# A change to a kernel

A Trainium2 kernel in Tile. Each change is traced through the code before it is run; then its result is given, and at the end why.

## The inputs

From the reference program:

~~~python
D_MODEL = 1024
BATCH = 1
SEQ = 1024
DEPTH = 2
N_MIXERS = 2
CONV_EXPAND = 2
CONV_WIDTH = D_MODEL * CONV_EXPAND
CONV_K = 3
HEAD_DIM = 64
HEADS_PER_GROUP = D_MODEL // HEAD_DIM
DILATED_GROUPS = ((128, 1), (512, 4), (2048, 16))
N_GROUPS = len(DILATED_GROUPS)
ATTN_WIDTH = HEADS_PER_GROUP * HEAD_DIM
QKV_COLS = N_GROUPS * 3 * ATTN_WIDTH
BLOCK = 128
N_BUCKETS = 32
MAX_DISTANCE = 2048
EPS = 1e-6
N_CONV_LAYERS = (DEPTH + 1) // 2
N_ATTN_LAYERS = DEPTH // 2
kernel_name = "hybrid_shortconv_dilated_attn_trunk"
_drawn_inputs = setup_inputs
def setup_inputs(seed: int = 0) -> dict:
    key = jax.random.key(seed)
    ks = jax.random.split(key, 12)
    f32 = jnp.float32
    nc, na = N_CONV_LAYERS, N_ATTN_LAYERS
    x = jax.random.normal(ks[0], (BATCH, SEQ, D_MODEL), f32)
    conv_norm = 1.0 + 0.1 * jax.random.normal(ks[1], (nc, D_MODEL), f32)
    conv_w_in = jax.random.normal(ks[2], (nc, D_MODEL, 4 * CONV_WIDTH), f32) * D_MODEL ** -0.5
    conv_w = jax.random.normal(ks[3], (nc, CONV_K, CONV_WIDTH), f32) * CONV_K ** -0.5
    conv_w_out = jax.random.normal(ks[4], (nc, CONV_WIDTH, D_MODEL), f32) * CONV_WIDTH ** -0.5
    attn_norm = 1.0 + 0.1 * jax.random.normal(ks[5], (na, D_MODEL), f32)
    attn_w_in = jax.random.normal(ks[6], (na, D_MODEL, QKV_COLS + ATTN_WIDTH), f32) * D_MODEL ** -0.5
    attn_q_gain = 1.0 + 0.1 * jax.random.normal(ks[7], (na, N_GROUPS, HEAD_DIM), f32)
    attn_k_gain = 1.0 + 0.1 * jax.random.normal(ks[8], (na, N_GROUPS, HEAD_DIM), f32)
    attn_w_out = jax.random.normal(ks[9], (na, ATTN_WIDTH, D_MODEL), f32) * ATTN_WIDTH ** -0.5
    rel_bias = 0.5 * jax.random.normal(ks[10], (N_BUCKETS, N_GROUPS * HEADS_PER_GROUP), f32)
    return {"x": x, "conv_norm": conv_norm, "conv_w_in": conv_w_in, "conv_w": conv_w,
            "conv_w_out": conv_w_out, "attn_norm": attn_norm, "attn_w_in": attn_w_in,
            "attn_q_gain": attn_q_gain, "attn_k_gain": attn_k_gain, "attn_w_out": attn_w_out,
            "rel_bias": rel_bias}
def setup_inputs(seed=0):
    import zlib
    import numpy as np
    out = dict(_drawn_inputs(seed))
    spreads = {}
    factors = {'attn_norm': 4.017, 'attn_q_gain': 8.0, 'attn_k_gain': 8.0}
    for name, (base, spread) in spreads.items():
        noise = np.random.default_rng([zlib.crc32(name.encode()), seed]).standard_normal(out[name].shape)
        drawn = base * np.exp(spread * noise) if base else spread * noise
        out[name] = __import__('jax').numpy.asarray(drawn.astype(out[name].dtype))
    for name, factor in factors.items():
        out[name] = (out[name] * factor).astype(out[name].dtype)
    return out
~~~

## The kernel

This version passes the check below. Parts that the changes do not touch are left out, as marked.

~~~python
import math
from contextlib import ExitStack
import numpy as np
import concourse.bass as bass
import concourse.tile as tile
from concourse import mybir
from concourse._compat import with_exitstack
F32 = mybir.dt.float32
F32R = mybir.dt.float32r
I32 = mybir.dt.int32
AF = mybir.ActivationFunctionType
OP = mybir.AluOpType
AX = mybir.AxisListType
PSUM = bass.MemoryType.PSUM
DRAM = bass.MemoryType.DRAM
P = 128
D = 1024
S = 1024
KT = D // P
HALF = 512
PAD = 64
E = 2048
NE = E // P
H = 16
HP = H // 2
G = 3
# ... lines 27 to 29 left out
def trunk(ctx: ExitStack, tc: tile.TileContext, a, out):
    nc = tc.nc
    consts = ctx.enter_context(tc.tile_pool(name="consts", bufs=1))
    dram = ctx.enter_context(tc.tile_pool(name="dram", bufs=1, space=DRAM))
    even = ctx.enter_context(tc.tile_pool(name="even", bufs=1, side="right"))
    nc.gpsimd.memset(even.tile([P, 8], F32, name="even"), 0.0)
    later = []
    def const(name, shape):
        t = consts.tile(shape, F32, name=name)
        later.append((t, name))
# ... lines 40 to 43 left out
    def raw_row(src):
        raw = wp.tile([P, 1024], F32, name="wraw", tag="wraw", bufs=2)
# ... lines 46 to 59 left out
    ident = const("ident", [P, P])
    cw = const("conv_w", [P, NE, 3])
# ... lines 62 to 73 left out
    sqacc = consts.tile([P, S], F32, name="sqacc")
# ... lines 75 to 77 left out
    def stats(hf, pool, tmp):
        h4 = slice(4 * hf, 4 * hf + 4)
        ps = pool.tile([P, HALF], F32, name="st", tag="st")
# ... lines 81 to 83 left out
    def spread(hf, src, pool):
        cs = slice(hf * HALF, hf * HALF + HALF)
        pb = pool.tile([P, HALF], F32, name="st", tag="st")
        for j in range(4):
            b = hf * 4 + j
            nc.tensor.transpose(pb[:, j * P:(j + 1) * P], src[:, b:b + 1].to_broadcast([P, P]), ident)
# ... lines 90 to 97 left out
    x1d = dram.tile([KT, P, S], F32, name="x1d")
# ... lines 99 to 102 left out
    qkd = dram.tile([HP, G, 2, P, S], F32, name="qkd")
    vd = dram.tile([HP, G, P, S], F32, name="vd")
    zd = dram.tile([HP, P, S], F32, name="zd")
    nld = dram.tile([HP, 2, S * 4], F32, name="nld")
    fd = dram.tile([HP, G, 2, S], F32, name="fd")
    ydc = dram.tile([2, NE, P, HALF], F32, name="ydc")
    def half(hf):
        return slice(hf * HALF, hf * HALF + HALF)
    with tc.tile_pool(name="wq", bufs=1) as wq, tc.tile_pool(name="sle", bufs=1) as sle, \
            tc.tile_pool(name="sl", bufs=1) as sl, \
            tc.tile_pool(name="fp", bufs=1, side="right") as fp, \
            tc.tile_pool(name="pp", bufs=3, space=PSUM) as pp, tc.tile_pool(name="cps", bufs=4, space=PSUM) as cps, tc.tile_pool(name="cst", bufs=1, space=PSUM) as cst:
        R2 = sqacc
        B, X = {}, {}
# ... lines 117 to 119 left out
        def ftile():
            t = fp.tile([P, HALF], F32, name="f", tag="f", bufs=12)
            return t
        def gtile():
            t = cp.tile([P, HALF], F32, name="g", tag="g", bufs=3)
            return t
        def raw_w(src, parts=1):
            t = wq.tile([P, 1024], F32, name="wr", tag="wr", bufs=2)
            for c in range(parts):
                cs = slice(c * 1024 // parts, (c + 1) * 1024 // parts)
                nc.sync.dma_start(t[:, cs], src[:, cs])
            return t
        def split_w(src):
            t = wq.tile([P, 2, HALF], F32R, name="ws", tag="ws", bufs=8)
# ... lines 134 to 136 left out
        def load_x(hf):
            for kt in range(KT):
                xt = X[hf, kt] = ftile()
                if kt % 4 == 0:
                    B[kt // 4, hf] = block("abfg"[2 * hf + kt // 4])
# ... lines 142 to 144 left out
                hi, lo = (B[kt // 4, hf][:, kt % 4, i] for i in range(2))
                nc.scalar.activation(hi, xt, AF.Copy, scale=g1[:, kt:kt + 1])
                nc.vector.scalar_tensor_tensor(lo, xt, g1[:, kt:kt + 1], hi.bitcast(F32), op0=OP.mult,
                                               op1=OP.subtract)
                if hf == kt == 0:
                    W[0] = [split_w(r0[:, :HALF])]
                if hf == 0 and kt == 1:
                    W[0].append(split_w(r0[:, HALF:]))
                if hf == 1:
                    square(0, kt)
        def square(hf, kt):
            cs = slice(hf * HALF, hf * HALF + HALF)
# ... lines 157 to 162 left out
        def mixed(T):
# ... lines 164 to 167 left out
            def put(n, i, t):
                if i == 0:
                    T[n] = block(" dcef"[n])
                nc.scalar.activation(T[n][:, i, 0], t, AF.Copy)
                nc.vector.tensor_tensor(T[n][:, i, 1], t, T[n][:, i, 0].bitcast(F32), op=OP.subtract)
            fourth = []
            for i in range(4):
# ... lines 175 to 177 left out
                put(1, i, a12)
                nc.vector.scalar_tensor_tensor(a22, a22, g1[:, i + 4:i + 5], a12, op0=OP.mult, op1=OP.subtract)
                put(2, i, a22)
                nc.vector.scalar_tensor_tensor(a11, a11, ng1[:, i:i + 1], a22, op0=OP.mult, op1=OP.add)
                put(3, i, a11)
                nc.vector.scalar_tensor_tensor(a21, a21, g1[:, i + 4:i + 5], a22, op0=OP.mult, op1=OP.subtract)
                fourth.append(a21)
                yield
            for i in range(4):
                put(4, i, fourth[i])
            yield
        rts = {}
        def row_stats(hf):
            cs = slice(hf * HALF, hf * HALF + HALF)
            ps = cst.tile([P, HALF], F32, name="st", tag="st")
# ... lines 193 to 196 left out
        def row_spread(hf):
            cs = slice(hf * HALF, hf * HALF + HALF)
            rt = rts[hf]
            pb = cst.tile([P, HALF], F32, name="st", tag="st")
            for j in range(4):
                nc.tensor.transpose(pb[:, j * P:(j + 1) * P], rt[:, j:j + 1].to_broadcast([P, P]), ident)
            nc.scalar.activation(R[:, cs], pb, AF.Copy)
            nc.scalar.activation(R2[:, cs], R[:, cs], AF.Square)
        def tables(v):
# ... lines 206 to 210 left out
            def use():
                pv = cst.tile([P, HALF], F32, name="st", tag="st")
# ... lines 213 to 222 left out
        def prepare(s1_, s2_):
            w = {}
            r1, r2 = raw_w(s1_, 2), raw_w(s2_, 2)
            lo_, up_ = slice(0, HALF), slice(HALF, 1024)
            def mix(x, y, op):
                t = wq.tile([P, HALF], F32, name="sr", tag="sr", bufs=3)
# ... lines 229 to 234 left out
            s1 = mix(r2[:, lo_], r2[:, up_], OP.add)
            s2 = mix(s1, r1[:, lo_], OP.subtract)
# ... lines 237 to 240 left out
            s3 = mix(r1[:, lo_], r2[:, lo_], OP.subtract)
# ... lines 242 to 245 left out
            s4 = mix(r1[:, up_], s2, OP.subtract)
            w[3] = split_w(s4)
            yield w
        def product(ps, w, b, new, end):
            for k in range(4):
                ws = slice(k * P, k * P + P)
                nc.tensor.matmul(ps, w[:, 0, ws], b[:, k, 0], start=new and k == 0, stop=False,
                                 skip_group_check=not new)
                nc.tensor.matmul(ps, w[:, 0, ws], b[:, k, 1], start=False, stop=False, skip_group_check=not new)
                nc.tensor.matmul(ps, w[:, 1, ws], b[:, k, 0], start=False, stop=end and k == 3,
                                 skip_group_check=not new)
# ... lines 257 to 263 left out
        def strassen(sources, pair, between, made):
# ... lines 265 to 267 left out
            for n in range(len(sources)):
                now = pair(n, w[n])
                nxt = prepare(*sources[n + 1]) if n + 1 < len(sources) else iter(())
                for at, (name, who) in enumerate(((1, now), (2, now), (4, last), (6, now), (5, now), (3, last), (7, now))):
# ... lines 272 to 274 left out
                    got = next(nxt, None)
                    if got is not None and len(w) == n + 1:
                        w.append(got)
# ... lines 278 to 280 left out
        with tc.tile_pool(name="rp", bufs=1, side="right") as rp, tc.tile_pool(name="cp", bufs=2, side="right") as cp, \
                tc.manual_schedule(engines={mybir.EngineType.PE}):
            R = rp.tile([P, S], F32, name="R")
            rel = cp.tile([33, G * H], F32, name="rel", tag="rel", bufs=1)
            VB, US, TS, SZ = {}, {}, {}, {}
            def vb_of(e):
                if e not in VB:
                    VB[e] = cp.tile([P, 2 + S], F32, name="vb", tag="vb")
                    nc.gpsimd.memset(VB[e][:, 0:2], 0.0)
                return VB[e]
            def gate_z(e, hf, z):
                nc.scalar.activation(z, z, AF.Silu)
                nc.gpsimd.tensor_tensor(z, z, R[:, half(hf)], op=OP.mult)
                SZ[e, hf] = z
            def taps(e, hf):
                t = gtile()
                o, vb = hf * HALF, VB[e]
                nc.scalar.activation(t, vb[:, o:o + HALF], AF.Copy, scale=cw[:, e, 0:1])
                nc.vector.scalar_tensor_tensor(t, vb[:, o + 1:o + 1 + HALF], cw[:, e, 1:2], t, op0=OP.mult, op1=OP.add)
                nc.vector.scalar_tensor_tensor(t, vb[:, o + 2:o + 2 + HALF], cw[:, e, 2:3], t, op0=OP.mult, op1=OP.add)
                TS[e, hf] = t
            def close(e, hf, b):
                t = TS[e, hf]
                nc.vector.tensor_tensor(t, b, t, op=OP.mult)
                nc.gpsimd.tensor_tensor(t, t, SZ[e, hf], op=OP.mult)
                nc.gpsimd.dma_start(ydc[hf, e], t)
            W = {}
            def products(k, hf, pool=cps):
                ps = pool.tile([P, HALF], F32, name="pp", tag="pp")
                for kt in range(KT):
                    w, b = W[k][kt // 4], B[kt // 4, hf]
                    ws = slice(kt % 4 * P, kt % 4 * P + P)
# ... lines 313 to 316 left out
            def evac(e, k, hf, ps):
                cs = half(hf)
# ... lines 319 to 327 left out
                else:
                    taps(e, hf)
                    close(e, hf, ps)
            def plain_w(e, k, parts):
                r = raw_w(a["conv_w_in"][e, k], parts)
                W[k] = [split_w(r[:, :HALF]), split_w(r[:, HALF:])]
            with tc.manual_schedule(engines={mybir.EngineType.Activation}):
                ps, T = {}, {}
                mix = mixed(T)
# ... lines 337 to 343 left out
                ps[2, 0] = products(2, 0)
                ps[0, 1] = products(0, 1)
                row_stats(0)
                for kt in range(KT):
                    square(1, kt)
                plain_w(0, 3, 2)
                ps[1, 1] = products(1, 1, pp)
                ps[2, 1] = products(2, 1, pp)
                row_spread(0)
                row_stats(1)
                for k in range(3):
                    evac(0, k, 0, ps[k, 0])
                next(mix)
                ps[3, 0] = products(3, 0, pp)
                row_spread(1)
                for k in range(3):
# ... lines 360 to 372 stand in the diff
                def p1():
                    v["x"] = pp.tile([P, HALF], F32, name="pp", tag="pp")
                    product(v["x"], w[1], B[0, 0], True, True)
                    v["m1"] = copied(v["x"])
                def p2():
                    z = cps.tile([P, HALF], F32, name="pp", tag="pp")
                    product(z, w[2], B[1, 0], True, True)
                    c11 = added(z, v["m1"])
                    if pr == 0:
                        nc.gpsimd.tensor_tensor(c11, c11, R2[:, half(0)], op=OP.mult)
                        US[e, 0] = c11
                    else:
                        nc.gpsimd.tensor_tensor(c11, c11, R[:, half(0)], op=OP.mult)
                        gate_z(e, 0, c11)
                def p6():
                    product(v["x"], w[6], T[2], False, True)
# ... lines 389 to 395 left out
                def p4():
                    product(v["x"], w[4], T[4], False, True)
                    if pr == 0:
                        nc.vector.tensor_tensor(vb_of(e)[:, 2:2 + HALF], v["x"], US[e, 0], op=OP.mult)
                        taps(e, 0)
                    else:
                        close(e, 0, v["x"])
                def p3():
                    product(v["z"], w[3], B[1, 1], False, True)
                    c12 = added(v["z"], v["u2"])
                    if pr == 0:
                        nc.gpsimd.tensor_tensor(c12, c12, R2[:, half(1)], op=OP.mult)
                        nc.vector.tensor_tensor(vb_of(e)[:, 2 + HALF:2 + S], v["c22"], c12, op=OP.mult)
                        taps(e, 1)
                    else:
                        nc.gpsimd.tensor_tensor(c12, c12, R[:, half(1)], op=OP.mult)
# ... lines 412 to 415 left out
            def between(n, at):
                e, pr = pairs[n]
                if at or pr:
# ... lines 419 to 425 left out
            strassen([[a["conv_w_in"][e, 2 * pr + i] for i in range(2)] for e, pr in pairs], pair, between,
                     lambda: next(mix))
        with tc.tile_pool(name="ev", bufs=1, side="right", reuse_waits="tile") as ev, tc.tile_pool(name="xb", bufs=1, side="right", reuse_waits="tile") as xb, \
                tc.tile_pool(name="sm", bufs=2, side="right", reuse_waits="tile") as sm, \
# ... lines 430 to 433 left out
            Y, part = {}, {}
            def parts_of(dst, i, src, scale=None):
                hi, lo = dst[:, i, 0], dst[:, i, 1]
                if scale is None:
                    nc.scalar.activation(hi, src, AF.Copy)
                    nc.vector.tensor_tensor(lo, src, hi.bitcast(F32), op=OP.subtract)
                else:
                    nc.scalar.activation(hi, src, AF.Copy, scale=scale)
                    nc.vector.scalar_tensor_tensor(lo, src, scale, hi.bitcast(F32), op0=OP.mult, op1=OP.subtract)
# ... lines 443 to 451 left out
            def x1_tile(hf, kt):
                t = ftile()
                nc.sync.dma_start(t, x1d[kt, :, half(hf)])
                return t
            B, T, V1, V3 = {}, {}, {}, {}
            WO, ps = {}, {}
            def chunk(hf, dt, q):
# ... lines 459 to 461 left out
                for k in range(4):
                    ws = slice(k * P, k * P + P)
# ... lines 464 to 466 left out
            def row(hf, dt):
                cs = half(hf)
# ... lines 469 to 474 left out
                if hf == 0:
                    if i == 0:
                        B[dt // 4, 0] = block("ef"[dt // 4])
                    parts_of(B[dt // 4, 0], i, x1, g2[:, dt:dt + 1])
# ... lines 479 to 512 left out
            for hf in range(2):
# ... lines 514 to 518 left out
                for n, dt in enumerate(order):
# ... lines 520 to 536 left out
            pairs = []
            for m in range(12):
                pairs += [("qk",) + units[2 * m], ("qk",) + units[2 * m + 1]]
                pairs += [("z", 2 * (m // 3 - 1))] if m in (3, 6) else []
                pairs += [("v", 2 * m)]
            pairs += [("z", 4), ("z", 6)]
# ... lines 543 to 553 left out
            def out_tile(which):
                return spare()[:, 2 * S + which * S:3 * S + which * S]
            due = {}
            def pair(n, w):
                p = pairs[n]
                kind = p[0]
                v, u = {}, {}
                def got(col, hf, t, ps=None):
                    cs = half(hf)
                    if kind == "qk":
# ... lines 564 to 566 left out
                        if "st" not in u:
                            u["st"] = sm.tile([P, 2, 32], F32, name="st", tag="st")
                        sq = ftile()
                        nc.scalar.activation(sq, t, AF.Square)
                        nc.vector.tensor_reduce(out=u["st"][:, col, hf * 16:(hf + 1) * 16],
                                                in_=sq.rearrange("p (c q) -> p c q", q=32), op=OP.add, axis=AX.X,
                                                apply_transpose=True)
                    elif kind == "v":
                        vt = spare()[:, col * S:col * S + S]
# ... lines 576 to 598 left out
                def norm():
                    pst = cst.tile([P, HALF], F32, name="st", tag="st")
                    nc.tensor.matmul(pst[:, :64], swap, u["st"].rearrange("p w c -> p (w c)"), start=True, stop=True)
# ... lines 602 to 632 left out
                def turn(col, q):
                    hp, g = units[p[1] + col]
                    vt = spare()[:, col * S + q * HALF:col * S + q * HALF + HALF]
# ... lines 636 to 638 left out
                    if q:
                        to = vd[hp, g].rearrange("(x q) (a f) -> a q x f", q=32, a=4)
                        for a in range(4):
                            nc.gpsimd.dma_start(to[a], o[32 * a:32 * a + 32].rearrange("q (x f) -> q x f", x=4))
# ... lines 643 to 647 left out
                def p1():
                    v["x"] = pp.tile([P, HALF], F32, name="pp", tag="pp")
                    product(v["x"], w[1], B[0, 0], True, True)
                    v["m1"] = copied(v["x"])
                def p2():
                    z = cps.tile([P, HALF], F32, name="pp", tag="pp")
                    product(z, w[2], B[1, 0], True, True)
# ... lines 655 to 667 left out
                def p3():
                    product(v["z"], w[3], B[1, 1], False, True)
# ... lines 670 to 693 left out
            def lower(i):
                if i == 0:
                    B[1, 1] = block("b")
                parts_of(B[1, 1], i, x1_tile(1, i + 4), g2[:, i + 4:i + 5])
            rest = {0: [(third, 0), (third, 1)], 1: [(third, 2)], 2: [(third, 3)], 3: [(fourth, 0), (fourth, 1)],
                    4: [(fourth, 2)], 5: [(fourth, 3), (lower, 0)], 6: [(lower, 1), (lower, 2)], 7: [(lower, 3)]}
            strassen([sources(p) for p in pairs], pair, between, lambda: None)
            for n in range(len(pairs), len(pairs) + 2):
                for at in range(7):
                    for f in due.pop((n, at), ()):
                        f()
    wp = ctx.enter_context(tc.tile_pool(name="wp", bufs=4, reuse_waits="tile"))
    with tc.tile_pool(name="sp", bufs=1, space=PSUM) as sp, tc.tile_pool(name="ptp", bufs=2, space=PSUM) as ptp, \
            tc.tile_pool(name="opp", bufs=2, space=PSUM) as opp, tc.tile_pool(name="pp1", bufs=1, space=PSUM) as pp1, \
            tc.tile_pool(name="sm", bufs=2, reuse_waits="tile") as sm, \
            tc.tile_pool(name="fbp", bufs=2, reuse_waits="tile") as fbp, \
            tc.tile_pool(name="ap", bufs=2, reuse_waits="tile") as ap, \
            tc.manual_schedule(engines={getattr(mybir.EngineType, e)
                                        for e in ("PE", "DVE", "Activation", "Pool", "SP")}):
# ... lines 713 to 719 stand in the diff
            for i in range(2):
                nc.sync.dma_start(QK[hp, g][i], qkd[hp, g, i])
        def load_z(hp):
            SZ[hp] = ap.tile([P, S], F32, name="sz", tag="sz", bufs=2)
            nc.sync.dma_start(SZ[hp], zd[hp])
        def load_v(hp, g):
            VS[hp, g] = ap.tile([P, P, 8], F32, name="V", tag="V", bufs=3)
# ... lines 727 to 732 stand in the diff
        turns = [0]
        def scores():
            turns[0] += 1
            return banks[turns[0] % 3]
        O = {}
        flip = [0]
        def copy(dst, src, s):
            flip[0] += 1
            if s == 0 and (flip[0] % 4 == 1 or flip[0] < 44):
                nc.vector.tensor_copy(dst, src)
            else:
                nc.scalar.activation(dst, src, AF.Copy)
        def attention(hp, g):
            u = {}
            lo, up = slice(0, 64), slice(64, 128)
            def prefetch():
                bt = []
                sk, w = ((sk0, 384), (sk1, 384), (sk2, 256))[g]
                for s in range(2):
                    b0 = ap.tile([P, 256], F32, name="bt", tag="bt", bufs=6)
                    rows = sk[2 * hp + s, 127:127 + P * w].rearrange("(i m) -> i m", m=w)
                    if g == 2:
# ... lines 755 to 761 stand in the diff
                u["nl"] = sm.tile([P, 8, 4], F32, name="nl", tag="nl", bufs=4)
# ... lines 763 to 769 stand in the diff
                    q, k = QK[hp, g]
                    ps = [scores() for _ in range(2)]
                    todo = []
                    flat = [t.rearrange("p a b -> p (a b)") for t in ps]
                    for n, j in enumerate(js) if g == 2 else ():
                        for h in range(2):
                            cols = slice((8 * h + j) * 64, (8 * h + j) * 64 + 64)
                            for s, hs in enumerate((lo, up)):
                                nc.tensor.matmul(flat[s][64 * h:64 * h + 64, n * 64:n * 64 + 64], q[hs, cols],
                                                 k[hs, cols], start=True, stop=True)
# ... lines 780 to 807 stand in the diff
                            exps.append((x, nm, L))
                            nc.vector.tensor_tensor_reduce(out=x, in0=flat[s][:, cols],
                                                           in1=u["bt"][s][:, bs], op0=OP.add, op1=OP.min, scale=-1.0,
                                                           scalar=3e38, accum_out=nm)
# ... lines 812 to 847 stand in the diff
                if g == 2:
# ... lines 849 to 855 stand in the diff
                else:
                    nc.gpsimd.dma_start(nld[hp, 1].rearrange("(n s f) -> s n f", n=2, f=16),
                                        u["nl"].rearrange("p (n c) e -> p n (c e)", n=2))
            def fetch_others(g):
                if g == 0:
                    ml[hp] = sm.tile([P, 2, 8, 4], F32, name="ml", tag="ml", bufs=2)
                for a, hs in enumerate((lo, up)):
                    nc.gpsimd.dma_start(ml[hp][hs, g].rearrange("p r e -> p (r e)"),
                                        nld[hp, g].rearrange("(i a k) -> a i k", a=2, k=32)[a])
            def weights():
                mls = ml[hp].rearrange("p g r e -> p r g e")
                nm = u["nl"][:, :, 0:2]
                f = sm.tile([P, 8, 3, 2], F32, name="f", tag="f", bufs=1)
                mx = sm.tile([P, 8, 1, 2], F32, name="mx", tag="mx", bufs=1)
                nc.vector.tensor_tensor(mx[:, :, 0], mls[:, :, 0, 0:2], mls[:, :, 1, 0:2], op=OP.min)
                nc.vector.tensor_tensor(mx[:, :, 0], mx[:, :, 0], nm, op=OP.min)
                nc.vector.tensor_tensor(f[:, :, 0:2], mx.to_broadcast([P, 8, 2, 2]), mls[:, :, :, 0:2], op=OP.subtract)
                nc.vector.tensor_tensor(f[:, :, 2], mx[:, :, 0], nm, op=OP.subtract)
                behind.append(lambda: nc.scalar.activation(f, f, AF.Exp))
                u["f"] = f, mx
            def shares():
                mls = ml[hp].rearrange("p g r e -> p r g e")
                L = u["nl"][:, :, 2:4]
                f, mx = u["f"]
                den = sm.tile([P, 8, 3, 2], F32, name="den", tag="den", bufs=1)
                fo = u["fo"] = sm.tile([P, 3, 2, 8], F32, name="fo", tag="fo", bufs=1)
# ... lines 882 to 887 left out
            def store_shares():
                for a, hs in enumerate((lo, up)):
                    nc.gpsimd.dma_start(fd[hp].rearrange("w s (i a r) -> a i w s r", a=2, r=8)[a], u["fo"][hs])
            def spread(w):
                fb = u["fb", w] = fbp.tile([P, S], F32, name="fb", tag="fb") if w else sqacc
                for s, hs in enumerate((lo, up)):
                    nc.gpsimd.dma_start(fb[hs], fd[hp, w, s][None, :].to_broadcast([64, S]))
            def scale(w):
                nc.vector.tensor_tensor(O[hp, w], O[hp, w], u["fb", w], op=OP.mult)
            def add(w):
                nc.gpsimd.tensor_tensor(O[hp, 1], O[hp, 1], O[hp, w], op=OP.add)
            def gate():
                nc.vector.tensor_tensor(SZ[hp], O[hp, 1], SZ[hp], op=OP.mult)
            def high():
                y2[hp] = parts_tile()
                nc.scalar.activation(y2[hp][:, 0], SZ[hp], AF.Copy)
            def low():
                nc.vector.tensor_tensor(y2[hp][:, 1], SZ[hp], y2[hp][:, 0].bitcast(F32), op=OP.subtract)
            def wide():
                for w in (2, 1, 0):
                    t = u["wide", w] = ap.tile([P, S], F32, name="qk", tag="qk", bufs=6)
# ... lines 909 to 914 left out
            def spread_last(hf):
                b0, b1, b2 = (scores().rearrange("p a b -> p (a b)") for _ in range(3))
                for w in (2, 1):
                    for r in range(8):
                        for a, b in enumerate((b0, b1)):
                            hs = slice(64 * a + 32 * hf, 64 * a + 32 * hf + 32)
                            nc.tensor.transpose(b.rearrange("p (w i r) -> p w r i", w=2, r=8)[:, w - 1, r],
                                                u["wide", w][hs, r * P:r * P + P], ident[hs, hs])
                mine = ident.rearrange("p (a h i) -> p h a i", a=2, h=2)[:, hf]
# ... lines 924 to 927 left out
                for w in (2, 1):
                    u["fb", w] = [b.rearrange("p (w i r) -> p w i r", w=2, r=8)[:, w - 1] for b in (b0, b1)]
            def last(hf, i):
                h, z = half(hf), SZ[hp][:, half(hf)]
                if i == 0:
                    for w in (2, 1):
                        for a, b in enumerate(u["fb", w]):
                            o = O[hp, w][:, h].rearrange("p (i a r) -> p a i r", a=2, r=8)[:, a]
                            nc.vector.tensor_tensor(o, o, b, op=OP.mult)
                    nc.vector.tensor_tensor(O[hp, 0][:, h], O[hp, 0][:, h], u["fb", 0], op=OP.mult)
                elif i == 1:
                    for w in (2, 0):
                        nc.vector.tensor_tensor(O[hp, 1][:, h], O[hp, 1][:, h], O[hp, w][:, h], op=OP.add)
                    nc.vector.tensor_tensor(z, O[hp, 1][:, h], z, op=OP.mult)
                    if hf == 0:
                        y2[hp] = [ap.tile([P, S], F32R, name="qk", tag="qk", bufs=6) for _ in range(2)]
                    nc.scalar.activation(y2[hp][0][:, h], z, AF.Copy)
                else:
                    nc.vector.tensor_tensor(y2[hp][1][:, h], z, y2[hp][0][:, h].bitcast(F32), op=OP.subtract)
            steps = []
            for q in range(2):
# ... lines 949 to 955 stand in the diff
            if g == 1:
                steps[-2].setdefault(0, []).append(lambda: fetch_others(0))
            elif g == 2:
                end.setdefault(1 if hp < 2 else 0, []).append(lambda: fetch_others(1))
            if g == 2:
                if hp == HP - 1:
                    steps[-2][3] = steps[-2].pop(LC)
                    end[3] = end.pop(LC)
                    todo = [(2, shares), (2, wide), (3, lambda: spread_last(0)), (3, lambda: last(0, 0)),
                            (3, lambda: last(0, 1))]
                    ending.update(turn=end.pop(LB)[0], weights=weights, spread=spread_last, last=last)
                else:
                    w, v, y = {0: (3, 11, 14), 1: (4, 11, 14), 2: (3, 10, 13)}.get(hp, (2, 9, 13))
                    todo = [(2, weights), (3, shares), (3, store_shares), (4, lambda: spread(2)),
                            (4, lambda: spread(1)), (4, lambda: spread(0)), (7, lambda: scale(2)),
                            (8, lambda: scale(1)), (8, lambda: add(2)), (9, lambda: scale(0)),
# ... lines 972 to 976 left out
                for lag, f in todo:
                    end.setdefault(lag, []).append(f)
            return steps, prefetch
        LB, LC = 2, 4
        LD = 15
        W, ending = {}, {}
        def dense(ps, kts, dt, hf, first, last):
            ws, cs = slice(dt * P, dt * P + P), half(hf)
            for kt in kts:
                whi, wlo = W[kt][:, 0], W[kt][:, 1]
                hi, lo = y2[kt] if kt == HP - 1 else (y2[kt][:, 0], y2[kt][:, 1])
                nc.tensor.matmul(ps, whi[:, ws], hi[:, cs], start=first and kt == kts[0], stop=False)
                nc.tensor.matmul(ps, whi[:, ws], lo[:, cs], start=False, stop=False)
# ... lines 990 to 993 left out
        def split(kt):
            W[kt] = parts_tile()
            nc.scalar.activation(W[kt][:, 0], raws[kt], AF.Copy)
        def split_low(kt):
            nc.vector.tensor_tensor(W[kt][:, 1], raws[kt], W[kt][:, 0].bitcast(F32), op=OP.subtract)
        def residual(dt, hf):
            nc.sync.dma_start(acc[dt][:, half(hf)], x1d[dt, :, half(hf)])
        def bank(name):
            if name in ("pd", "po"):
                return (pp1 if name == "pd" else opp).tile([P, HALF], F32, name=name, tag=name)
            t = scores() if name == "ps" else ptp.tile([P, 4, P], F32, name=name, tag=name)
            return t.rearrange("p a b -> p (a b)")
        sums, behind = [], []
        def some(kts, dt, hf, name):
            ps = bank(name)
            dense(ps, kts, dt, hf, True, True)
            sums.append((ps, acc[dt][:, half(hf)]))
# ... lines 1011 to 1014 left out
        steps, at = [], {}
        for un in units:
            st, prefetch = attention(*un)
            at[un] = len(steps), prefetch
            steps += st
        begins, extra = {}, {}
        for un, (k, prefetch) in at.items():
            begins.setdefault(max(-1, k - 6), []).extend([prefetch, lambda un=un: loads(*un)])
        tiles = [(dt, hf) for hf in range(2) for dt in range(KT)]
        def when(k, f, *x):
            begins.setdefault(k, []).append(lambda: f(*x))
# ... lines 1026 to 1029 left out
        for i, (dt, hf) in enumerate(tiles):
            when(31 + i, residual, dt, hf)
        for r in range(3):
            k0 = at[2 * r + 2, 0][0] + LD + (r == 0)
            k = k0
            for i, (dt, hf) in enumerate(tiles):
                late = k >= len(steps)
                name = "pd"
                if late:
                    name = {5: "ps", 7: "ps", 9: "pt", 10: "pt", 11: "po", 12: "po", 14: "pt", 15: "pt"}.get(i, "pd")
                extra.setdefault(k, []).append(lambda r=r, dt=dt, hf=hf, name=name:
                                               some((2 * r, 2 * r + 1), dt, hf, name))
                k += (i % 2 if i < 13 else 0) if late else 1
        for kt in range(KT):
            k = (at[kt // 2 * 2 + 2, 0][0] + 3 if kt < 6 else len(steps) - 8) + kt % 2
            when(k - 5 - kt % 2, fetch, kt)
            when(k, split, kt)
            when(k + 2, split_low, kt)
        when(len(steps), ending["turn"])
        when(len(steps), ending["weights"])
        for f in begins.pop(-1):
            f()
        k = 0
        while k < len(steps) + LC - 1 or any(x >= k for x in extra):
            add_sums()
# ... lines 1055 to 1060 stand in the diff
                behind.pop()()
            for f in extra.get(k, ()):
                f()
            for f in begins.get(k, ()):
                f()
            while behind:
                behind.pop()()
            k += 1
        def close(ps, dt, hf):
            x = acc[dt][:, half(hf)]
            nc.vector.tensor_tensor(x, ps, x, op=OP.add)
            nc.sync.dma_start(out[dt, :, half(hf)], x)
        last = ending["last"]
        add_sums()
        first = [(dt, hf, bank(name)) for (dt, hf), name in zip(tiles, ("po", "po", "pd", "pt", "pt"))]
        for dt, hf, ps in first:
            dense(ps, (6,), dt, hf, True, False)
# ... lines 1078 to 1080 left out
        for dt, hf, ps in first:
            dense(ps, (7,), dt, hf, False, True)
        last(1, 1)
        for dt, hf, ps in first[:2]:
            close(ps, dt, hf)
        last(1, 2)
        for dt, hf, ps in first[2:]:
            close(ps, dt, hf)
        for i, (dt, hf) in enumerate(tiles[5:]):
            ps = bank(("ps", "ps", "ps", "po", "po", "pd", "pt", "pt", "ps", "ps", "ps")[i])
# ... lines 1091 to 1096 left out
def onehots():
# ... lines 1098 to 1100 left out
    for v, (step, dil, ok) in enumerate([
# ... lines 1102 to 1105 left out
        row = np.where(ok, t5_bucket(np.clip(step, 0, 128) * dil), 32)
# ... lines 1107 to 1112 left out
def kernel(x, conv_norm, conv_w_in, conv_w, conv_w_out, attn_norm, attn_w_in, attn_q_gain, attn_k_gain, attn_w_out,
# ... lines 1114 to 1118 left out
    wi = np.asarray(conv_w_in)[0].reshape(D, 4, NE, P)
# ... lines 1120 to 1125 left out
    arrays = {
# ... lines 1127 to 1129 left out
        "conv_w_in": f(wi[:, [2, 1, 3, 0]].reshape(KT, P, 4, NE, P).transpose(3, 2, 1, 0, 4).reshape(NE, 4, P, D)),
        "conv_w": f(np.asarray(conv_w)[0].reshape(3, NE, P).transpose(2, 1, 0)),
# ... lines 1132 to 1140 left out
        "ident": np.eye(P, dtype=np.float32),
# ... lines 1142 to 1146 left out
    o = nc.dram_tensor("out_x", (KT, P, S), F32, kind="ExternalOutput").ap()
# ... lines 1148 to 1150 left out
    return f(r.results[0]["out_x"].reshape(D, S).T).reshape(1, S, D)
~~~

## The check

Each version is built for the chip and then run in the instruction-level simulator with its race detector on. The run must end, and the outputs must be finite and agree with the reference within bounds. A version can fail by a data race, a semaphore race, a deadlock, NaN or inf, wrong values, a read of memory that it has not written, or a refusal by the build. The simulator fills memory that was never written with NaN and refuses most reads of bytes that still belong to an earlier tile. Tile gives a tile its slot at its first write; tiles of one tag take their slots in the order in which the code first writes them, while other ready work may be reordered; a deadlock over slots is found when the kernel is built.

## Change 1, to the kernel above

~~~diff
--- before.py
+++ after.py
@@ -360,13 +360,16 @@
                     evac(0, k, 1, ps[k, 1])
                 evac(0, 3, 0, ps[3, 0])
                 evac(0, 3, 1, products(3, 1))
-            for k in range(4):
+            for k in range(2):
                 plain_w(1, k, 2)
-                if k < 3:
+                next(mix)
+                if k == 0:
                     next(mix)
                 for hf in range(2):
                     evac(1, k, hf, products(k, hf))
-            pairs = [(e, pr) for e in range(2, NE) for pr in range(2)]
+                    if k:
+                        taps(1, hf)
+            pairs = [(e, pr) for e in range(1, NE) for pr in range(2)][1:]
             def pair(n, w):
                 e, pr = pairs[n]
                 v = {}
@@ -713,7 +716,7 @@
         def parts_tile():
             t = ap.tile([P, 2, S], F32R, name="y2", tag="y2", bufs=7)
             return t
-        QK, VS, SZ, y2, part, ml = {}, {}, {}, {}, {}, {}
+        QK, VS, WS, SZ, y2, part, ml = {}, {}, {}, {}, {}, {}, {}
         acc = [ap.tile([P, S], F32, name="acc", tag=f"acc{dt}", bufs=1) for dt in range(KT)]
         def loads(hp, g):
             QK[hp, g] = [ap.tile([P, S], F32, name="qk", tag="qk", bufs=6) for _ in range(2)]
@@ -727,6 +730,11 @@
             for q in range(2):
                 nc.sync.dma_start(VS[hp, g][:, 64 * q:64 * q + 64].rearrange("p a b -> p (a b)"),
                                   vd[hp, g, :, half(q)])
+            if g < 2:
+                t = WS[hp, g] = ap.tile([P, P + 1, 8], F32, name="W", tag="W", bufs=2)
+                t = t.rearrange("p a b -> p (a b)")
+                nc.sync.dma_start(t[:64, 1:S + 1], vd[hp, g, 64:])
+                nc.sync.dma_start(t[64:, :S], vd[hp, g, :64])
         banks = [sp.tile([P, 4, P], F32, name="ps", tag=f"ps{i}") for i in range(3)]
         for t in banks:
             nc.vector.memset(t, 0.0)
@@ -755,7 +763,9 @@
                         for hs in (lo, up):
                             nc.sync.dma_start(b0[hs, :64], rows[:64, :64])
                     else:
-                        nc.sync.dma_start(b0, rows[:, :256])
+                        nc.sync.dma_start(b0[lo], rows[:64, :256])
+                        nc.sync.dma_start(b0[up, 64:], rows[64:128, 64:256])
+                        nc.sync.dma_start(b0[up, :64], rows[64:128, 192:256])
                     bt.append(b0)
                 u["bt"] = bt
             def begin():
@@ -763,7 +773,7 @@
             def nml(j, s):
                 return u["nl"][:, j, s:s + 1], u["nl"][:, j, 2 + s:3 + s]
             def make(js, first):
-                c, xs, pts, exps = [], [], [], []
+                c, xs, pts, exps, pt = [], [], [], [], []
                 def A():
                     if first:
                         begin()
@@ -780,28 +790,26 @@
                         todo.append((slice(n * 64, n * 64 + 64), j, slice(0, 64)))
                         if n % 2 == 0:
                             c.append((n // 2, j, 2 * j, True, True))
+                    x0 = 0
                     for n, j in enumerate(js) if g < 2 else ():
                         alone = j == 0 if g == 0 else j < 4
-                        x0, nk = 2 * n, 1 if alone else 2
                         b = 2 * (j % 4) + j // 4 if g == 1 else j
-                        vb = [b] if alone else [b - 1, b]
-                        kv = slice(vb[0] * P, (b + 1) * P)
-                        for s, hs in enumerate((lo, up)):
-                            out_ = ps[s][:, x0:x0 + nk].rearrange("p a b -> p (a b)")
-                            if alone:
-                                nc.tensor.matmul(out_, q[hs, b * P:(b + 1) * P], k[hs, kv], start=True, stop=True)
-                        if not alone:
-                            for h in range(2):
+                        w = P if alone else 192
+                        if alone:
+                            for s, hs in enumerate((lo, up)):
+                                nc.tensor.matmul(flat[s][:, x0:x0 + P], q[hs, b * P:(b + 1) * P],
+                                                 k[hs, b * P:(b + 1) * P], start=True, stop=True)
+                        else:
+                            for h, to, at_, m in ((0, 0, -P, 192), (1, 64, -64, P), (1, 0, 64, 64)):
                                 for s, hs in enumerate((lo, up)):
-                                    nc.tensor.matmul(ps[s][64 * h:64 * h + 64, x0:x0 + 2].rearrange("p a b -> p (a b)")
-                                                     [:, 64 * h:64 * h + 192],
+                                    nc.tensor.matmul(flat[s][64 * h:64 * h + 64, x0 + to:x0 + to + m],
                                                      q[hs, b * P + 64 * h:b * P + 64 * h + 64],
-                                                     k[hs, kv.start + 64 * h:kv.start + 64 * h + 192],
-                                                     start=True, stop=True)
-                        todo.append((slice(x0 * P, (x0 + nk) * P), j, slice(0 if nk == 2 else 128, 256)))
-                        c.extend((x0 + i, j, vb[i], i == 0, i == nk - 1) for i in range(nk))
+                                                     k[hs, b * P + at_:b * P + at_ + m], start=True, stop=True)
+                        todo.append((slice(x0, x0 + w), j, slice(128, 256) if alone else slice(0, 192)))
+                        c.append((x0, j, b, alone))
+                        x0 += w
                     for s in range(2):
-                        xs.append(ap.tile([P, 4, P], F32, name="xs", tag="xs", bufs=6))
+                        xs.append(ap.tile([P, 3, P], F32, name="xs", tag="xs", bufs=6))
                         for cols, j, bs in todo:
                             nm, L = nml(j, s)
                             x = xs[s].rearrange("p a b -> p (a b)")[:, cols]
@@ -812,36 +820,78 @@
                 def E():
                     for x, nm, L in exps:
                         nc.scalar.activation(x, x, AF.Exp, bias=nm, scale=-1.0, accum_out=L)
+                def corners():
+                    if g == 2:
+                        return
+                    for s in range(2):
+                        pt.append(ptp.tile([P, 4, P], F32, name="pt", tag="pt"))
+                    n = 0
+                    for x0, j, b, alone in c:
+                        if not alone:
+                            for h, hs in enumerate((lo, up)):
+                                for s in range(2):
+                                    x = xs[s].rearrange("p a b -> p (a b)")
+                                    to = (lo, up)[h ^ s]
+                                    nc.tensor.matmul(pt[s].rearrange("p a b -> p (a b)")
+                                                     [to, 256 + 64 * n:256 + 64 * n + 64],
+                                                     x[hs, x0:x0 + 64], ident[hs, hs], start=True, stop=True)
+                            n += 1
                 def B():
-                    n = len(c)
+                    n = len(c) * P + sum(64 for x in c if g < 2 and not x[3])
                     for s in range(2):
-                        pt = ptp.tile([P, 4, P], F32, name="pt", tag="pt")
-                        for i in range(n):
-                            nc.tensor.transpose(pt[:, i], xs[s][:, c[i][0]], ident)
-                        pts.append(ap.tile([P, 4, P], F32, name="pts", tag="pts", bufs=6))
-                        copy(pts[s][:, :n], pt[:, :n], s)
+                        x = xs[s].rearrange("p a b -> p (a b)")
+                        if g == 2:
+                            pt.append(ptp.tile([P, 4, P], F32, name="pt", tag="pt"))
+                        for i in range(len(c)):
+                            x0 = i * P if g == 2 else c[i][0] + (0 if c[i][3] else 64)
+                            nc.tensor.transpose(pt[s][:, i], x[:, x0:x0 + P], ident)
+                        pts.append(ap.tile([P, 3, P], F32, name="pts", tag="pts", bufs=6))
+                        copy(*(y.rearrange("p a b -> p (a b)")[:, :n] for y in (pts[s], pt[s])), s)
                 def C():
-                    for q in ((0, 1) if g == 2 else (js[0] // 4,)):
-                        if js[0] == 0 or (g < 2 and js[0] == 4):
+                    V = VS[hp, g]
+                    if js[0] == 0:
+                        for q in range(2):
                             u["po", q] = opp.tile([P, HALF], F32, name="po", tag="po")
-                    V = VS[hp, g]
-                    for i, (x, j, vb, f, l) in enumerate(c):
-                        for a in range(2) if g == 2 else ():
-                            for s, hs in enumerate((lo, up)):
+                    first = {(h, s) for h in range(2) for s in range(2)} if js[0] == 0 else set()
+                    if g == 2:
+                        for i, (x, j, vb, f, l) in enumerate(c):
+                            for a in range(2):
+                                for s, hs in enumerate((lo, up)):
+                                    for h in range(2):
+                                        rows = slice(64 * h, 64 * h + 64)
+                                        nc.tensor.matmul(u["po", h][hs, (vb + a) * 64:(vb + a) * 64 + 64],
+                                                         V[rows, hs, vb + a], pts[s][rows, i, 64 * a:64 * a + 64],
+                                                         start=True, stop=True)
+                    else:
+                        def put(h, s, hs, j, w, p):
+                            po = u["po", h][hs]
+                            po = po.rearrange("p (n t c) -> p n c t", n=2, c=4)[:, j // 4, j % 4] if g == 1 else \
+                                po[:, 64 * j:64 * j + 64]
+                            nc.tensor.matmul(po, w, p, start=(h, s) in first, stop=True, skip_group_check=True)
+                            first.discard((h, s))
+                        n = 256
+                        for x0, j, b, alone in c:
+                            if not alone:
+                                w = WS[hp, g].rearrange("p a b -> p (a b)")
                                 for h in range(2):
-                                    rows = slice(64 * h, 64 * h + 64)
-                                    nc.tensor.matmul(u["po", h][hs, (vb + a) * 64:(vb + a) * 64 + 64],
-                                                     V[rows, hs, vb + a], pts[s][rows, i, 64 * a:64 * a + 64],
-                                                     start=True, stop=True)
-                        for s, hs in enumerate((lo, up)) if g < 2 else ():
-                            po = u["po", j // 4][hs]
-                            po = po.rearrange("p (s c) -> p c s", c=4) if g == 1 else \
-                                po.rearrange("p (b t) -> p b t", b=4)
-                            nc.tensor.matmul(po[:, j % 4], V[:, hs, vb], pts[s][:, i], start=f, stop=l)
-                    if js[-1] == 7 or (g < 2 and js[-1] == 3):
-                        for q in ((0, 1) if g == 2 else (js[0] // 4,)):
+                                    for s, hs in enumerate((lo, up)):
+                                        rs = (lo, up)[h ^ s]
+                                        p = pts[s].rearrange("p a b -> p (a b)")[rs, n:n + 64]
+                                        if s:
+                                            b0 = 512 + b + (1 if h else -1)
+                                            put(h, s, hs, j, w[rs, b0:b0 + 505:8], p)
+                                        else:
+                                            put(h, s, hs, j, V[rs, hs, b - 1 + h], p)
+                                n += 64
+                        for i, (x0, j, b, alone) in enumerate(c):
+                            for h in range(2):
+                                for s, hs in enumerate((lo, up)):
+                                    put(h, s, hs, j, (V if alone else WS[hp, g])[:, hs, b],
+                                        pts[s][:, i, 64 * h:64 * h + 64])
+                    if js[-1] == 7:
+                        for q in range(2):
                             finish(q)
-                return [A, B, C, E]
+                return [A, B, C, E, corners]
             def finish(q):
                 if q == 0:
                     O[hp, g] = ap.tile([P, S], F32, name="o", tag="o", bufs=5)
@@ -849,7 +899,9 @@
                     nc.vector.tensor_copy(O[hp, g].rearrange("p (i a h r) -> p h r a i", a=2, h=2, r=4)[:, q],
                                           u["po", q].rearrange("p (r a i) -> p r a i", r=4, a=2))
                 else:
-                    nc.vector.tensor_copy(O[hp, g][:, half(q)], u["po", q])
+                    m = (8, 2)[g]
+                    nc.vector.tensor_copy(O[hp, g].rearrange("p (n h t) -> p h n t", n=m, h=2)[:, q],
+                                          u["po", q].rearrange("p (n t) -> p n t", n=m))
             def store():
                 if g == 0:
                     nc.gpsimd.dma_start(nld[hp, 0].rearrange("(b t e) -> t b e", b=8, e=4), u["nl"])
@@ -949,7 +1001,7 @@
                 for js in ([[2 * q, 2 * q + 4, 2 * q + 1, 2 * q + 5]] if g == 2 else
                            [[4 * q, 4 * q + 1], [4 * q + 2, 4 * q + 3]]):
                     st = make(js, not steps)
-                    steps.append({lag: [f] for lag, f in zip((0, LB, LC, "exps"), st)})
+                    steps.append({lag: [f] for lag, f in zip((0, LB, LC, "exps", "corners"), st)})
             end = steps[-1]
             if g < 2:
                 end.setdefault(1, []).append(store)
@@ -1055,6 +1107,9 @@
             for lag in (0, 1, LC, 3, *range(LC + 1, 17), LB):
                 for f in steps[k - lag].get(lag, ()) if 0 <= k - lag < len(steps) else ():
                     f()
+                if lag == 0 and LB <= k < len(steps) + LB:
+                    for f in steps[k - LB].get("corners", ()):
+                        f()
             for f in steps[k].get("exps", ()) if k < len(steps) else ():
                 f()
             while behind:
~~~

### Trace

1. Hunks in order.
- Conv prologue: the plain path for `e = 1` keeps `k = 0, 1`; `next(mix)` is redistributed; `taps(1, hf)` is added; `pairs` starts at `(1, 1)`. Touches tags `g` (bufs 3), `vb`, and `TS`.
- New dict `WS`.
- `load_v`: new SBUF tile `W` `[P, 129, 8]`, bufs 2, two DMAs from `vd`.
- `prefetch`: `b0` (tag `bt`) loaded in three pieces.
- `make`: list `pt` added.
- `A`: scores packed at width 192 or 128; `xs` shrinks to `[P, 3, P]`.
- New `corners`: matmuls into `pt[s]` columns 256 to 383. `B` transposes into the same tiles. `C` allocates both `po` tiles at `js[0] == 0` and accumulates through `put`.
- `finish`: new layout for `g < 2`.
- `steps` and main loop: `corners` of step `k - LB` is issued after lag 0.

2. Conv prologue. Are the generator and `g` slots consistent? `mixed` yields five times. Before: one early call, three in the loop, the fifth through `made`. After: one early, two at `k = 0`, one at `k = 1`, again four. `taps(1, 0)` and `taps(1, 1)` hold two of three `g` slots until `close(1, hf)` in pair `(1, 1)`. `taps(2, 0)` takes the third slot in `p4` of pair `(2, 0)`, deferred by `(4, last)`, after `close(1, 0)`. The slot order is the same as for the later pairs. The evac branches that fill `VB[1]` and the body of `between` are left out.

3. Does `C` read `WS` bytes that no DMA wrote? The lower rows hold flat columns 1 to 1024, with `t[p, c] = vd[64+p, c-1]`. The upper rows hold columns 0 to 1023, with `t[p, c] = vd[p-64, c]`. A column is `d*8 + b`.
- Main read `WS[:, hs, b]` happens only when not alone, so `b >= 1` (g 0: `j` 1 to 7; g 1: `b` in 1, 3, 5, 7). Columns run from 1 to 1023, written in both halves. The lower rows give the upper half of block `b-1`, the upper rows the lower half of block `b`.
- Corner, `s = 1, h = 0`: `rs = up`, `b0 = 511 + b`, 64 elements, last `b0 + 504`, at most 1022. Content: lower half of block `b-1`, head 1.
- Corner, `s = 1, h = 1`: `rs = lo`, `b0 = 513 + b`; for `b = 7` the last is 1024, inside the written range. Content: upper half of block `b`.
All reads land on written bytes, and dim 0 alone selects partitions.

4. Do scores, bias and values line up? For `h = 0` the keys are `bP-128` to `bP+64`, bias `rows[:64, 0:192]`. For `h = 1` columns 64 to 191 hold keys `bP-64` to `bP+64`, bias columns 64 to 191; columns 0 to 63 hold keys `bP+64` to `bP+128`, and `b0[up, :64] = rows[64:128, 192:256]` matches. The alone case uses `128:256`, loaded for both halves. The window `x0+64` to `x0+192` is keys `bP-64` to `bP+64` for both halves, matching `WS`. For `s = 0` the corner uses `V[lo, lo, b-1]` and `V[up, lo, b]`, also matching. Widths: 320 (g 0 first step), 256 (g 1 alone), 384 in the other g 0 and g 1 steps; `n` in `B` gives the same numbers and fits `[P, 3, P]`.

5. Written-bits in `po`. For `js[0] == 0` each `(h, s)` gets one `start=True`, on bank `h`, partitions `hs`, so two quadrants, and `s = 0, 1` do not disturb each other. Later writes find clear bits and overwrite, then add; columns are `64j` onward for g 0 and stride 4 for g 1, disjoint per `j`. This is the first idiom in the Trainium skill, "PSUM — Partial Sum Buffer". `finish` maps g 0 token `128j + 64h + t` from column `64j + t`; g 1 column `n*256 + 4t + c` goes to token `512n + 256h + 4t + c`, which equals `4*(128n + 64h + t) + c`. Correct.

6. Row tiles in `C`. The corner puts use `rs = (lo, up)[h ^ s]`. For bank `h = 0`: `s = 0` reads rows `lo` and writes partitions `lo`; `s = 1` reads rows `up` and writes partitions `up`. Two row tiles write one bank, in different quadrants. For a second corner block, `(h, s)` repeats the same row tile on the same quadrants. The measured collision concerns one bank and quadrant, so no shared quadrant arises here, though the vendor sentence quoted there speaks of the whole bank.

7. Row tiles in `corners`. The operands are `x[hs, x0:x0+64]` and `ident[hs, hs]`, so `h` picks the row tile. Sequence for one block:
- `h=0, s=0`: row 0, bank `pt[0]`, partitions `lo`.
- `h=0, s=1`: row 0, `pt[1]`, `up`.
- `h=1, s=0`: row 64, `pt[0]`, `up`.
- `h=1, s=1`: row 64, `pt[1]`, `lo`.
Second block: `pt[0]` `lo` again comes from row 0, `pt[1]` `up` from row 0, and so on. Each bank and quadrant pair always sees one row tile; `to = (lo, up)[h ^ s]` is the line that arranges it. But `pt[0]` as a bank is written by row tile 0 and row tile 64 with one matmul between and no wait, on disjoint partitions. Under the stricter per-bank rule this would be a conflict; under the measured bank-by-quadrant rule it is not.

8. `corners` against `B` in the same bank. The transposes use all 128 rows and carry `start`, clearing bits but not data; the corner data at columns 256 onward stays and nothing accumulates there. With one corner (g 0 first step) `n = 320` reads columns 256 to 319, written on all 128 partitions by the two `h` writes. A full-array transpose follows 64-row matmuls into shared quadrants, with `C` matmuls issued between; matmuls start and end in program order according to the Trainium skill, "TensorE: Matmul & The Clock Gate", and the collision note concerns tiles of one tiling mode.

9. Slots. `pt` (2 slots): `corners(k-2)` first writes them in iteration `k`; the previous holders are released by the copies in `B(k-3)`, issued an iteration earlier. For g 1 alone steps the first write is in `B`. `po` (2 slots): both are now held for a whole unit; `finish(0)` and `finish(1)` are issued in the last `C`, before the next unit's first `C`. `W` (2 slots): `load_v` is called from lines left out. Users alternate g 0, g 1, with g 2 in between not using `W`; last reads sit in each unit's final `C`. A `W` load blocking the sync queue only waits on PE work of two `W` users earlier, (hp, 0) before (hp+1, 0), six steps apart. SBUF: `W` adds 2 × 4128 = 8256 bytes, `xs` and `pts` free 12 × 512 = 6144; growth is about 2 KiB and the total cannot be formed.

10. Weighing. Reads, indices and accumulation close. Remaining risks: the per-bank row-tile rule in steps 6 and 7, a `W` slot cycle under manual ordering, and SBUF space. The riskiest new access is the paired row-tile write into `pt[s]` and `po`, closed by `(lo, up)[h ^ s]`, which keeps each quadrant to one row tile. The forecast is a pass, with a bank conflict as the likeliest alternative.

Verdict before the run: it passes the check (chance of passing: 66 in 100).

### Result

The version passed the check. It also gave the right result on a Trainium2 chip.

## Why change 1 passed

A near version failed with a data race:

~~~text
PsumBankConflict: PSUM bank conflict (core 0): PE WRITE(po_13164) and the earlier PE WRITE(po_13164) both use PSUM bank 5, partitions 0-31, and nothing orders them: the earlier instruction is PE instruction #6996 and engine PE is only synchronized with PE instructions through #6983. PSUM collision: two Tensor Engine matmuls from different row tiles (stationary operands at SBUF partitions 0 and 64, tiling mode 64x64) write the same PSUM bank quadrant (partitions 0-63 and 0-63) without ordering. The PE array runs different row tiles of one tiling mode concurrently; on trn2 this is NRT error 1004 (PSUM_COLLISION) at 4 or more fp32 columns per matmul and silently wrong sums at 1-2 columns.
[cut]
~~~

From that version to this one (the hunks that bear on the fault; 2 others are left out):

~~~diff
--- before.py
+++ after.py
@@ -850,9 +850,8 @@
                 def C():
                     V = VS[hp, g]
-                    first = set()
-                    for q in ((0, 1) if g == 2 else (js[0] // 4,)):
-                        if js[0] == 0 or (g < 2 and js[0] == 4):
+                    if js[0] == 0:
+                        for q in range(2):
                             u["po", q] = opp.tile([P, HALF], F32, name="po", tag="po")
-                            first = {0, 1}
+                    first = {(h, s) for h in range(2) for s in range(2)} if js[0] == 0 else set()
                     if g == 2:
                         for i, (x, j, vb, f, l) in enumerate(c):
@@ -865,16 +864,15 @@
                                                          start=True, stop=True)
                     else:
-                        def put(s, hs, j, qs, w, p):
-                            po = u["po", j // 4][hs]
-                            po = po.rearrange("p (s c) -> p c s", c=4) if g == 1 else \
-                                po.rearrange("p (b t) -> p b t", b=4)
-                            nc.tensor.matmul(po[:, j % 4, qs], w, p, start=s in first, stop=True,
-                                             skip_group_check=True)
-                            first.discard(s)
+                        def put(h, s, hs, j, w, p):
+                            po = u["po", h][hs]
+                            po = po.rearrange("p (n t c) -> p n c t", n=2, c=4)[:, j // 4, j % 4] if g == 1 else \
+                                po[:, 64 * j:64 * j + 64]
+                            nc.tensor.matmul(po, w, p, start=(h, s) in first, stop=True, skip_group_check=True)
+                            first.discard((h, s))
                         n = 256
                         for x0, j, b, alone in c:
                             if not alone:
                                 w = WS[hp, g].rearrange("p a b -> p (a b)")
-                                for h, qs in enumerate((lo, up)):
+                                for h in range(2):
                                     for s, hs in enumerate((lo, up)):
                                         rs = (lo, up)[h ^ s]
~~~

The riskiest new writes are the corner matmuls in `C`. Their operands are taken at `rs = (lo, up)[h ^ s]`, so for a fixed `s` the row tile flips with `h`, while the output partitions `hs` depend on `s` alone.

The deciding rule is in the message and agrees with the measurement in the Trainium skill, "PSUM — Partial Sum Buffer": unordered matmuls from different row tiles of one tiling mode must not write one bank and quadrant.

The near version chose the bank with `po = u["po", j // 4][hs]`, the same for both `h`. For `s = 0`, `h = 0` (rows `lo`) and `h = 1` (rows `up`) both wrote partitions 0 to 63 of one `po` tile. That is likely the pair in the message: stationary operands at partitions 0 and 64, tiling 64x64, partitions 0-63 twice.

This version uses `po = u["po", h][hs]` and allocates both tiles at `js[0] == 0`. Bank 0 takes rows `lo` into partitions `lo` and rows `up` into `up`; bank 1 takes them crossed. Among these 64x64 matmuls each bank and quadrant sees one row tile. The vendor sentence on that page forbids two row tiles in a whole bank, which is stricter than the message; this version does that on disjoint quadrants and was right on the chip.

The trace in hindsight. Step 6 decided it: with the bank picked by `h`, each quadrant of `po` keeps one row tile among the 64x64 matmuls. Step 10 credits `(lo, up)[h ^ s]` for both `pt[s]` and `po`; that holds for `pt[s]`, but the near version had the same `rs` line and failed, so for `po` the guard is `u["po", h]`.

Step 9's "six steps apart" holds as the count of steps that lie between the two units, 4 of (hp, 1) and 2 of (hp, 2); from the first step of (hp, 0) to the first step of (hp+1, 0) it is 4 + 4 + 2 = 10.

Steps 2 and 9 rested on left-out lines (the call of `made`, the evac branches, the `load_v` calls). The result settles the per-bank doubt for the checker, the `W` slot cycle and SBUF space.

To carry over. When a change splits matmuls into 64-row pieces, list for each one the operand start partition, the PSUM tile and the output partitions, and check that no bank and quadrant is written from two row tiles of one tiling mode without ordering. Check the index that selects the PSUM tile as well as the one that selects the rows.
